# GpSimd modulation path: ordering of the constant memsets and a two-buffer staging pipeline for the remaining `w_mod` columns

A Trainium2 kernel in raw Bass, reviewed for correctness before it was run.

## The reference

~~~python
import jax, jax.numpy as jnp
from jax import lax
import numpy as np
D_MODEL = 1024
BATCH = 1
SEQ = 1024
DEPTH = 1
CTX_LEN = 256
GRID_W = 64
D_MIX = D_MODEL
HEAD_DIM = 64
D_ATTN = D_MIX // 2
N_Q_HEADS = D_ATTN // HEAD_DIM
N_KV_HEADS = 2
Q_PER_KV = N_Q_HEADS // N_KV_HEADS
D_KV = N_KV_HEADS * HEAD_DIM
D_LRU = D_MIX - D_ATTN
LRU_BLOCKS = 8
LRU_BLOCK = D_LRU // LRU_BLOCKS
CONV_W = 4
CONV_PAD_LEFT = 2
RG_C = 8.0
ROPE_THETA = 10000.0
ROPE_FREQS = HEAD_DIM // 4
Q_BLOCK = 128
D_IN = D_ATTN + 2 * D_KV + 2 * D_LRU
PEER_HEADS = 8
PEER_NKEYS = 128
PEER_N = PEER_NKEYS * PEER_NKEYS
PEER_DKEY = 256
PEER_TOPK = 16
PEER_CHUNK = 128
N_MOD = 6
EPS = 1e-6
kernel_name = "hybrid_rglru_gqa_peer_prefix_dit"
def rmsnorm(x, g):
    x32 = x.astype(jnp.float32)
    y = x32 * lax.rsqrt(jnp.mean(x32 * x32, axis=-1, keepdims=True) + EPS)
    return (y * g.astype(jnp.float32)).astype(x.dtype)
def modulate(h, shift, scale):
    return h * (1.0 + scale) + shift
def split_heads(t, n):
    return t.reshape(t.shape[:-1] + (n, HEAD_DIM))
def group_q(q):
    return q.reshape(q.shape[:2] + (N_KV_HEADS, Q_PER_KV, HEAD_DIM))
def axial_rope(x, row, col):
    inv = ROPE_THETA ** (-jnp.arange(ROPE_FREQS, dtype=jnp.float32) / ROPE_FREQS)
    ang = jnp.stack([row.astype(jnp.float32)[:, None] * inv,
                     col.astype(jnp.float32)[:, None] * inv], axis=1)
    cos = jnp.cos(ang)[None, :, None].astype(x.dtype)
    sin = jnp.sin(ang)[None, :, None].astype(x.dtype)
    xp = x.reshape(x.shape[:-1] + (2, 2, ROPE_FREQS))
    x1, x2 = xp[..., 0, :], xp[..., 1, :]
    out = jnp.stack([x1 * cos - x2 * sin, x1 * sin + x2 * cos], axis=-2)
    return out.reshape(x.shape)
def attend(q, k, v):
    s = jnp.einsum('bqkgd,bskd->bkgqs', q, k).astype(jnp.float32) * (HEAD_DIM ** -0.5)
    p = jax.nn.softmax(s, axis=-1).astype(v.dtype)
    return jnp.einsum('bkgqs,bskd->bqkgd', p, v)
def latent_attention(q, k_all, v_all):
    B, T = q.shape[:2]
    nb = T // Q_BLOCK
    qb = jnp.moveaxis(q.reshape(B, nb, Q_BLOCK, N_KV_HEADS, Q_PER_KV, HEAD_DIM), 1, 0)
    ob = lax.map(lambda qq: attend(qq, k_all, v_all), qb)
    return jnp.moveaxis(ob, 0, 1).reshape(B, T, D_ATTN)
def dwconv(x, w, b):
    T = x.shape[1]
    xp = jnp.pad(x, ((0, 0), (CONV_PAD_LEFT, CONV_W - 1 - CONV_PAD_LEFT), (0, 0)))
    return sum(xp[:, j:j + T] * w[j] for j in range(CONV_W)) + b
def rglru_coeffs(x, wa, ba, wi, bi, lam):
    xb = x.reshape(x.shape[:2] + (LRU_BLOCKS, LRU_BLOCK))
    r = jax.nn.sigmoid(jnp.einsum('btni,nij->btnj', xb, wa).reshape(x.shape) + ba)
    i = jax.nn.sigmoid(jnp.einsum('btni,nij->btnj', xb, wi).reshape(x.shape) + bi)
    log_a = -RG_C * r.astype(jnp.float32) * jax.nn.softplus(-lam.astype(jnp.float32))
    a = jnp.exp(log_a)
    b = jnp.sqrt(jnp.maximum(-jnp.expm1(2.0 * log_a), 0.0)) * (i * x).astype(jnp.float32)
    return a, b
def linear_scan(a, b, reverse):
    def combine(l, r):
        return l[0] * r[0], r[0] * l[1] + r[1]
    return lax.associative_scan(combine, (a, b), axis=1, reverse=reverse)[1]
def rglru_bidir(xc, xl, wa, ba, wi, bi, lam):
    yc, yl = 0.0, 0.0
    for d, reverse in ((0, False), (1, True)):
        ac, bc = rglru_coeffs(xc, wa[d], ba[d], wi[d], bi[d], lam[d])
        hc = linear_scan(ac, bc, reverse)
        h0 = hc[:, 0] if reverse else hc[:, -1]
        al, bl = rglru_coeffs(xl, wa[d], ba[d], wi[d], bi[d], lam[d])
        edge = -1 if reverse else 0
        bl = bl.at[:, edge].add(al[:, edge] * h0)
        hl = linear_scan(al, bl, reverse)
        yc = yc + hc
        yl = yl + hl
    return yc.astype(xc.dtype), yl.astype(xl.dtype)
def peer(h, wq, subkeys, u, v):
    shp = h.shape
    chunks = h.reshape(-1, PEER_CHUNK, D_MODEL)
    def one(xc):
        q = (xc @ wq).reshape(PEER_CHUNK, PEER_HEADS, 2, PEER_DKEY // 2)
        s = jnp.einsum('nhpd,hpkd->nhpk', q, subkeys).astype(jnp.float32)
        s1, i1 = lax.top_k(s[:, :, 0], PEER_TOPK)
        s2, i2 = lax.top_k(s[:, :, 1], PEER_TOPK)
        cand_s = (s1[..., :, None] + s2[..., None, :]).reshape(PEER_CHUNK, PEER_HEADS, PEER_TOPK * PEER_TOPK)
        cand_i = (i1[..., :, None] * PEER_NKEYS + i2[..., None, :]).reshape(PEER_CHUNK, PEER_HEADS, PEER_TOPK * PEER_TOPK)
        top_s, pos = lax.top_k(cand_s, PEER_TOPK)
        idx = jnp.take_along_axis(cand_i, pos, axis=-1)
        g = jax.nn.softmax(top_s, axis=-1).astype(xc.dtype)
        act = jax.nn.gelu(jnp.einsum('nhkd,nd->nhk', u[idx], xc))
        return jnp.einsum('nhk,nhkd->nd', g * act, v[idx])
    return lax.map(one, chunks).reshape(shp)
def setup_inputs(seed: int = 0) -> dict:
    key = jax.random.key(seed)
    ks = jax.random.split(key, 26)
    f32 = jnp.float32
    def nrm(k, shape, scale):
        return jax.random.normal(k, shape, f32) * scale
    def gain(k, n):
        return 1.0 + 0.02 * jax.random.normal(k, (DEPTH, n), f32)
    a0 = jax.random.uniform(ks[25], (DEPTH, 2, D_LRU), f32, 0.9, 0.999)
    rg_lambda = jnp.log(a0) - jnp.log1p(-a0)
    return {
        "x": nrm(ks[0], (BATCH, SEQ, D_MODEL), 1.0),
        "c": nrm(ks[1], (BATCH, D_MODEL), 1.0),
        "ctx": nrm(ks[2], (BATCH, CTX_LEN, D_MODEL), 1.0),
        "c_ctx": nrm(ks[3], (D_MODEL,), 1.0),
        "w_mod": nrm(ks[4], (DEPTH, D_MODEL, N_MOD * D_MODEL), 0.5 * D_MODEL ** -0.5),
        "b_mod": nrm(ks[5], (DEPTH, N_MOD * D_MODEL), 0.01),
        "g_pre_mix": gain(ks[6], D_MODEL),
        "g_post_mix": gain(ks[7], D_MODEL),
        "g_pre_ffn": gain(ks[8], D_MODEL),
        "g_post_ffn": gain(ks[9], D_MODEL),
        "w_in": nrm(ks[10], (DEPTH, D_MODEL, D_IN), D_MODEL ** -0.5),
        "q_norm_g": gain(ks[11], HEAD_DIM),
        "k_norm_g": gain(ks[12], HEAD_DIM),
        "conv_w": nrm(ks[13], (DEPTH, CONV_W, D_LRU), CONV_W ** -0.5),
        "conv_b": nrm(ks[14], (DEPTH, D_LRU), 0.01),
        "rg_wa": nrm(ks[15], (DEPTH, 2, LRU_BLOCKS, LRU_BLOCK, LRU_BLOCK), LRU_BLOCK ** -0.5),
        "rg_ba": nrm(ks[16], (DEPTH, 2, D_LRU), 0.01),
        "rg_wi": nrm(ks[17], (DEPTH, 2, LRU_BLOCKS, LRU_BLOCK, LRU_BLOCK), LRU_BLOCK ** -0.5),
        "rg_bi": nrm(ks[18], (DEPTH, 2, D_LRU), 0.01),
        "rg_lambda": rg_lambda,
        "w_out": nrm(ks[19], (DEPTH, D_MIX, D_MODEL), D_MIX ** -0.5),
        "peer_wq": nrm(ks[20], (DEPTH, D_MODEL, PEER_HEADS * PEER_DKEY), D_MODEL ** -0.5),
        "peer_subkeys": nrm(ks[21], (DEPTH, PEER_HEADS, 2, PEER_NKEYS, PEER_DKEY // 2), (PEER_DKEY // 2) ** -0.5),
        "peer_u": nrm(ks[22], (DEPTH, PEER_N, D_MODEL), D_MODEL ** -0.5),
        "peer_v": nrm(ks[23], (DEPTH, PEER_N, D_MODEL), D_MODEL ** -0.5),
    }
def reference(x, c, ctx, c_ctx, w_mod, b_mod, g_pre_mix, g_post_mix, g_pre_ffn, g_post_ffn,
              w_in, q_norm_g, k_norm_g, conv_w, conv_b, rg_wa, rg_ba, rg_wi, rg_bi, rg_lambda,
              w_out, peer_wq, peer_subkeys, peer_u, peer_v):
    B, T, _ = x.shape
    C = ctx.shape[1]
    ROWS = T // GRID_W
    row = jnp.repeat(jnp.arange(ROWS, dtype=jnp.int32), GRID_W)
    col = jnp.tile(jnp.arange(GRID_W, dtype=jnp.int32), ROWS)
    silu_c = jax.nn.silu(c)
    silu_cc = jax.nn.silu(c_ctx)
    cuts = [D_ATTN, D_ATTN + D_KV, D_ATTN + 2 * D_KV, D_ATTN + 2 * D_KV + D_LRU]
    for l in range(DEPTH):
        last = l == DEPTH - 1
        mod_x = (silu_c @ w_mod[l] + b_mod[l]).reshape(B, N_MOD, 1, D_MODEL)
        mod_c = (silu_cc @ w_mod[l] + b_mod[l]).reshape(N_MOD, 1, D_MODEL)
        sh1, sc1, g1, sh2, sc2, g2 = (mod_x[:, i] for i in range(N_MOD))
        csh1, csc1, cg1, csh2, csc2, cg2 = (mod_c[i] for i in range(N_MOD))
        px = modulate(rmsnorm(x, g_pre_mix[l]), sh1, sc1) @ w_in[l]
        pc = modulate(rmsnorm(ctx, g_pre_mix[l]), csh1, csc1) @ w_in[l]
        qx, kx, vx, lx, zx = jnp.split(px, cuts, axis=-1)
        qc, kc, vc, lc, zc = jnp.split(pc, cuts, axis=-1)
        qx = axial_rope(rmsnorm(split_heads(qx, N_Q_HEADS), q_norm_g[l]), row, col)
        kx = axial_rope(rmsnorm(split_heads(kx, N_KV_HEADS), k_norm_g[l]), row, col)
        kc = rmsnorm(split_heads(kc, N_KV_HEADS), k_norm_g[l])
        vc = split_heads(vc, N_KV_HEADS)
        k_all = jnp.concatenate([kc, kx], axis=1)
        v_all = jnp.concatenate([vc, split_heads(vx, N_KV_HEADS)], axis=1)
        attn_x = latent_attention(group_q(qx), k_all, v_all)
        yc, yl = rglru_bidir(dwconv(lc, conv_w[l], conv_b[l]), dwconv(lx, conv_w[l], conv_b[l]),
                             rg_wa[l], rg_ba[l], rg_wi[l], rg_bi[l], rg_lambda[l])
        lru_x = yl * jax.nn.gelu(zx)
        mix_x = jnp.concatenate([attn_x, lru_x], axis=-1) @ w_out[l]
        x_mid = x + g1 * rmsnorm(mix_x, g_post_mix[l])
        if not last:
            qc = rmsnorm(split_heads(qc, N_Q_HEADS), q_norm_g[l])
            attn_c = attend(group_q(qc), kc, vc).reshape(B, C, D_ATTN)
            lru_c = yc * jax.nn.gelu(zc)
            mix_c = jnp.concatenate([attn_c, lru_c], axis=-1) @ w_out[l]
            ctx = ctx + cg1 * rmsnorm(mix_c, g_post_mix[l])
            hc2 = modulate(rmsnorm(ctx, g_pre_ffn[l]), csh2, csc2)
            ctx = ctx + cg2 * rmsnorm(peer(hc2, peer_wq[l], peer_subkeys[l], peer_u[l], peer_v[l]), g_post_ffn[l])
        hx2 = modulate(rmsnorm(x_mid, g_pre_ffn[l]), sh2, sc2)
        ffn_x = peer(hx2, peer_wq[l], peer_subkeys[l], peer_u[l], peer_v[l])
        x = x_mid + g2 * rmsnorm(ffn_x, g_post_ffn[l])
    return x
_drawn_inputs = setup_inputs
def setup_inputs(seed=0):
    import zlib
    import numpy as np
    out = dict(_drawn_inputs(seed))
    spreads = {}
    factors = {'g_post_ffn': 8.0, 'q_norm_g': 8.0, 'k_norm_g': 8.0, 'rg_ba': 8.0, 'rg_bi': 6.926}
    for name, (base, spread) in spreads.items():
        noise = np.random.default_rng([zlib.crc32(name.encode()), seed]).standard_normal(out[name].shape)
        drawn = base * np.exp(spread * noise) if base else spread * noise
        out[name] = __import__('jax').numpy.asarray(drawn.astype(out[name].dtype))
    for name, factor in factors.items():
        out[name] = (out[name] * factor).astype(out[name].dtype)
    return out
~~~

## The kernel before

This version failed with a data race:

~~~text
RaceCondition: Serialization hazard (Pool instruction with Q7 core 0 writing SBUF partitions 32-47 then Pool instruction with Q7 core 2 writing SBUF partitions 32-47): the earlier instruction is Pool instruction #14 and engine Pool is only synchronized with Pool instructions through #13 when the current instruction issues; two Q7 cores both reading, or both writing, the same 16 SBUF partitions at the same time can corrupt data and hang the Pool engine (seen on trn2 hardware). Make the Pool engine wait for the earlier instruction's completion before it issues the current one.
Earlier instruction:
I-232 :  PL Memset wait:S[pool_chain]>=3 out=[dt.float32@one_a2_set+32:[[1, 1], [1, 1]]] mode=Const constant=1065353216 
Current instruction:
I-233 :  PL Memset out=[dt.float32@rows_set:[[1024, 128], [1, 1024]]] mode=Const constant=1065353216  update:S[rows_ready]++1
~~~

Parts that the change does not touch are left out, as marked.

~~~python
from contextlib import ExitStack
import numpy as np
import concourse.bass as bass
from concourse import mybir
ALU = mybir.AluOpType
ACT = mybir.ActivationFunctionType
AX = mybir.AxisListType.X
F32 = mybir.dt.float32
U32 = mybir.dt.uint32
P = 128
D = 1024
KT = D // P
SEQ, CTX = 1024, 256
GRID_W = 64
NX, NC_ = SEQ // P, CTX // P
NTOK = NX + NC_
HD = 64
NQ, NKV = 8, 2
D_ATTN = NQ * HD
D_KV = NKV * HD
D_LRU = 512
LF = D_LRU // P
D_IN = D_ATTN + 2 * D_KV + 2 * D_LRU
QKV = D_ATTN + 2 * D_KV
CONV_W, PADL = 4, 2
GAP = 3
XLW = PADL + CTX + GAP + SEQ + 1
LW = CTX + GAP + SEQ
RG_C = 8.0
KEYS = CTX + SEQ
PH, NK, DK = 8, 128, 128
TOPK = 16
SLOTS = PH * TOPK
HALF_SLOTS = SLOTS // 2
RING = 8
QUADS, QP = 4, 32
SELS = 8
EPS = 1e-6
NEG = -3.0e38
GELU_C, GELU_K = 0.044715, 0.7978845608028654
ATT_T = 3 * NQ
STRIDE = 2 * SLOTS
LEAD, TAIL = 60, 4
RUN = 4
MIXED = 3 * (SLOTS - TAIL - LEAD)
IDX_CUT = 32
G2_AT, TURN = 30, 56
HEAD_EVERY, FIRST_T = 4, 3
OUT_AT, ROWS_AT, HXT_AT, Q_AT = 35, 43, 46, 48
QT_AT, S_AT = (56, 61), (58, 63)
COLS_AHEAD = 8
IN_LOOP = (2, 5, 8, 8)
IN_FIRST = (11, 11, 11, 7)
MIX_AT, XM_AT = 83, 88
class Chain:
    def __init__(self, eng, sem):
        self.eng, self.sem, self.k = eng, sem, 0
    def step(self, ins):
        self.k += 1
        return ins.then_inc(self.sem, 1)
    def sync(self):
        self.eng.wait_ge(self.sem, self.k)
    def link(self, ins):
        self.step(ins)
        self.sync()
    def link_alone(self, ins, passed):
        self.link(ins)
        self.eng.sem_inc(passed, 1)
def layer(nc, t):
    with ExitStack() as ctx:
        def sb(name, shape, dt=F32):
            return ctx.enter_context(nc.sbuf_tensor(name, shape, dt))
        def sem(name):
            return ctx.enter_context(nc.semaphore(name))
        ident = sb("ident", [P, P])
        wbig = sb("wbig", [P, KT * 2048])
        KVL, ZQ = KT * (2 * D_KV + D_LRU), KT * 512
        w_kvl = wbig[:, 0:KVL].rearrange("p (t n) -> p t n", t=KT)
        w_q = wbig[:, KVL:KVL + ZQ].rearrange("p (t n) -> p t n", t=KT)
        w_z = wbig[:, KVL + ZQ:KVL + 2 * ZQ].rearrange("p (t n) -> p t n", t=KT)
        bd = wbig[:, KVL + 2 * ZQ:KVL + 2 * ZQ + 16 * P].rearrange("p (j n) -> p j n", j=16)
        wq = wbig[:, :].rearrange("p (t n) -> p t n", t=KT)
        skT = sb("skT", [P, 2 * PH, NK])
        kT = sb("kT", [P, NKV, KEYS])
        v = sb("v", [P, NTOK, D_KV])
        rows = sb("rows", [P, D])
        G1, A2, B2, G2 = (32 * i for i in range(4))
        one_a2 = sb("one_a2", [P, 1])
        modc = sb("modc", [P, 4, KT])
        gcol = sb("gcol", [P, KT])
        iota16 = sb("iota16", [P, TOPK])
        small = sb("small", [P, 64])
        convw = sb("convw", [P, LF, CONV_W])
        convb = sb("convb", [P, LF])
        lrub = sb("lrub", [P, 2, 2, LF])
        lam = sb("lam", [P, 2, LF])
        lt = sb("lt", [P, 5, 2 * LF])
        lruk = sb("lruk", [P, 2 * LF])
        ARENA = 28752
        arena = sb("arena", [P, ARENA])
        at = [0]
        def view(n, *dims):
            assert at[0] + n <= ARENA, at[0] + n
            a = arena[:, at[0]:at[0] + n]
            at[0] += n
            if dims:
                names = "abcd"[:len(dims)]
                a = a.rearrange("p (%s) -> p %s" % (" ".join(names), " ".join(names)),
                                **dict(zip(names, dims)))
            return a
        XL = view(LF * XLW, LF, XLW)
        Z = view(LF * SEQ, LF, SEQ)
        lru_at = at[0]
        xp = view(2 * D, 2, D)
        hT = view(KT * 2 * P, KT, 2 * P)
        cosr = view(NTOK * HD, NTOK, HD)
        sinr = view(NTOK * HD, NTOK, HD)
        tabs = view(4 * NTOK * HD, 4, NTOK, HD)
        gq = view(2 * HD, 2, HD)
        early_at = at[0]
        qk = view(640)
        rot = view(768)
        swp = view(640)
        junk = view(D)
        stage_at = at[0]
        staged = view(4 * 512, 4, 512)
        at[0] = lru_at
        cu0 = view(LW)
        tr, ti, av, bv = (view(2 * LW, 2, LW) for _ in range(4))
        hf0 = view(LW)
        hb = view(LW)
        assert at[0] >= stage_at + 4 * 512
        ones = view(P)
        csil = view(2 * KT, 2, KT)
        zt_at = at[0]
        zt = view(SEQ)
        at[0] = zt_at
        qst = view(4 * P)
        def cu(f):
            return cu0 if f == 0 else XL[:, f - 1, 0:LW]
        def hf(f):
            return cu0 if f % 2 else hf0
        at[0] = 0
        wm_lo = view(4 * 2048, 4, 2048)
        wm_hi = wbig[:, KVL:KVL + 4 * 2048].rearrange("p (t n) -> p t n", t=4)
        at[0] = early_at
        bmod = view(2 * D)
        at[0] = stage_at
        rowm = view(512)
        ccol = view(2 * KT, 2, KT)
        sil32 = view(KT * QP, KT, QP)
        def wm(kt):
            return (wm_lo, wm_hi)[kt // 4][:, kt % 4, :]
        ATT_AT = ARENA - 4096
        at[0] = ATT_AT
        acc = view(8 * 512, 8, 512)
        at[0] = ATT_AT
        pr = view(KEYS)
        pT = view(KEYS, NTOK, P)
        qc = view(4 * P, 4, P)
        lc = view(4 * P, 4, P)
        att = view(4 * P, 4, P)
        at[0] = 0
        wo = view(KT * D, KT, D)
        ring = view(RING * D, RING, D)
        xm_new, xm_next, xm_cur, hx_new = (view(D) for _ in range(4))
        mix = pr[:, 0:D]
        sq = pT.rearrange("p t n -> p (t n)")[:, 0:D]
        hxT = view(KT * P, KT, P)
        sel = view(SELS * QP, SELS, QP)
        hot = view(2 * QP)
        wT = view(P)
        idxf = view(P)
        ff = hxT.rearrange("p t n -> p (t n)")
        act_, gx, wt, gate, top = (view(SLOTS) for _ in range(5))
        cand = view(TOPK * TOPK)
        cnd2 = view(TOPK * TOPK)
        tv = view(2 * TOPK, 2, TOPK)
        pabu = cand[:, 0:P].bitcast(U32).rearrange("p (a h k) -> p a h k", a=2, h=4)
        selv = cand[:, P:2 * P].rearrange("p (a h k) -> p a h k", a=2, h=4)
        q_tok = pr[:, 0:D]
        q_T = pT[:, 0:8, :]
        oneh = mix.rearrange("p (h k a) -> p h k a", h=4, k=TOPK)
        ixu = sb("ixu", [P, PH, 2, TOPK], U32)
        posu = sb("posu", [P, PH, TOPK], U32)
        idx_new = sb("idx_new", [P, SLOTS], U32)
        idx_u = sb("idx_u", [P, SLOTS], U32)
        idx_t, idx_v = view(P).bitcast(U32), view(P).bitcast(U32)
        assert at[0] <= ATT_AT
        psum = ctx.enter_context(nc.psum_tensor("psum", [P, 8 * 512], F32))
        def bank(b, n=1):
            return psum[:, 512 * b:512 * (b + n)]
        hx_cur = bank(6, 2)
        ffn = bank(4, 2)
        wT_ps = bank(4)[:, 0:P]
        idxT_ps = bank(2)[:, 0:P]
        def score_at(n):
            return 512 * 3 if isinstance(n, int) and n == 0 else 0
        def first_pv(h):
            return bank(6 + h % 2)[0:64, 2 * P:3 * P]
        def similar(u, i):
            return bank(2 * u + i // 4)[:, (i % 4) * NK:(i % 4 + 1) * NK]
        def u_place(c, j):
            if isinstance(c, int) and c == 0:
                return j
            return SLOTS + LEAD + 3 * RUN * (j // (2 * RUN)) + j % (2 * RUN) - STRIDE
        def v_place(c, j):
            if j < LEAD or isinstance(c, int) and c == NX - 1:
                return SLOTS + j
            if j < SLOTS - TAIL:
                return SLOTS + LEAD + 3 * RUN * ((j - LEAD) // RUN) + 2 * RUN + (j - LEAD) % RUN
            return SLOTS + LEAD + MIXED + j - (SLOTS - TAIL)
        def landed(eng, c, place):
            r = place % RING
            eng.wait_ge(got[r], c * (16 * STRIDE // RING) + 16 * (place // RING + 1))
            return r
        q_scr = nc.dram_tensor("q_scr", (NX, P, 4 * P), F32, kind="Internal").ap()
        l_scr = nc.dram_tensor("l_scr", (LF, P, SEQ), F32, kind="Internal").ap()
        S = {n: sem(n) for n in (
            "consts_made", "vec_chain", "act_chain", "pool_chain", "c_loaded", "bmod_loaded", "gcol_loaded",
            "gains_loaded", "wm_loaded0", "wm_loaded1", "wm_loaded2", "wm_loaded3", "wm_used", "sub_loaded",
            "rows_ready", "acc_zeroed", "acc_loaded", "staged_in", "mod_summed", "mod_rows", "mod_out",
            "silu_ready", "tanh_c", "g1_ready", "a2_ready", "b2_ready", "g2_ready",
            "modT_ready", "row_out", "modc_ready", "kvl_loaded", "w_q_loaded", "w_z_loaded", "x_loaded", "x_sq",
            "x_var", "x_sd", "xn_ready", "xT_first", "xT_ready", "hT_vec", "hT_act", "qkv_ready", "lru_ready",
            "z_ready", "lz_out", "qk_sq", "qk_var", "qk_sd", "rot_ready", "qkT_ready", "q_staged",
            "ff_free", "s_used", "k_staged", "q_stored", "tab_loaded", "lruw_loaded", "bd_zeroed", "bd_loaded",
            "xl_padded", "conv_done", "gates_r", "gates_i", "r_out", "i_out", "lru_a", "lru_m", "lru_i", "lru_s",
            "lru_free", "lru_out", "lc_first", "lru_stored", "z_sq", "z_tanh", "z_in", "lam_abs", "lam_exp",
            "lruk_ready", "wq_loaded", "wq_last", "wo_loaded",
            "q_loaded", "l_loaded", "xc_loaded", "scores_ready", "negmax_ready", "probs_ready", "probs_normed",
            "pt_ready", "pt_out", "pv_ready", "att_ready", "out_half", "mix_sq", "mix_var", "mix_sd",
            "xm_ready", "xm_sq", "xm_var", "xm_sd", "hx_ready", "hxT_ready", "hxT_out", "q_ready",
            "q_out", "qT_ready", "qT_out", "s_ready",  "gate_in", "gate_exp",
            "top_passed", "idx_ready", "xm_moved", "idx_taken", "idxT_ready", "idxT_copied", "idxT_taken", "hot_made", "u_opened",
            "v_opened", "u_used", "v_used",
            "gelu_in", "gelu_tanh", "w_ready", "wT_ready", "sel_ready", "ffn_ready", "ffn_sq", "ffn_var",
            "ffn_sd", "ffn_out",  "out_ready", "out_stored")}
        got = [sem(f"got{r}") for r in range(RING)]
        block = ctx.enter_context(nc.Block())
        def wait(eng, name, val):
            if isinstance(val, int) and val <= 0:
                return
            eng.wait_ge(S[name], val)
        @block.sync
        def _(sp):
            for i, name in enumerate(("c", "c_ctx")):
                sp.dma_start(ccol[:, i, :], t[name].rearrange("(p t) -> p t", p=P)).then_inc(S["c_loaded"], 16)
            sp.dma_start(bmod[0:1, :], t["b_mod"][:, 0:2 * D]).then_inc(S["bmod_loaded"], 16)
            wmv = t["w_mod"].rearrange("(p t) n -> p t n", p=P)
            for i in range(4):
                dst = (wm_lo, wm_hi)[i // 2][:, 2 * (i % 2):2 * (i % 2) + 2, :]
                sp.dma_start(dst, wmv[:, 2 * i:2 * i + 2, 0:2 * D]).then_inc(S["wm_loaded%d" % i], 16)
                if i == 0:
                    sp.dma_start(xp, t["xin"][0:2].rearrange("t p d -> p t d")).then_inc(S["x_loaded"], 16)
            sp.dma_start(gcol[:, :], t["g_pre_mix"]).then_inc(S["gcol_loaded"], 16)
            w_inv = t["w_in"].rearrange("(t p) n -> p t n", p=P)
            sp.dma_start(w_kvl, w_inv[:, :, D_ATTN:QKV + D_LRU]).then_inc(S["kvl_loaded"], 16)
            sp.dma_start(cosr, t["cos"]).then_inc(S["tab_loaded"], 16)
            sp.dma_start(sinr, t["sin"]).then_inc(S["tab_loaded"], 16)
            for i, name in enumerate(("q_norm_g", "k_norm_g")):
                sp.dma_start(gq[:, i, :], t[name].broadcast_to([P, HD])).then_inc(S["tab_loaded"], 16)
            def load_x_pair(m):
                sp.wait_ge(S["xT_ready"], m)
                sp.dma_start(xp, t["xin"][2 * m:2 * m + 2].rearrange("t p d -> p t d")).then_inc(S["x_loaded"], 16)
            load_x_pair(1)
            sp.wait_ge(S["wm_used"], 1)
            sp.dma_start(w_q, w_inv[:, :, 0:D_ATTN]).then_inc(S["w_q_loaded"], 16)
            sp.dma_start(w_z, w_inv[:, :, QKV + D_LRU:D_IN]).then_inc(S["w_z_loaded"], 16)
            for dst, name in ((lrub, "lru_bias"), (lam, "rg_lambda"), (convw, "conv_w"), (convb, "conv_b")):
                sp.dma_start(dst[:], t[name]).then_inc(S["lruw_loaded"], 16)
            sp.wait_ge(S["acc_zeroed"], 1)
            sp.dma_start(acc[0:1, :, :], t["b_mod"][:, 2 * D:6 * D].rearrange("o (i n) -> o i n", i=8))\
                .then_inc(S["acc_loaded"], 16)
            sp.wait_ge(S["rows_ready"], 1)
            for g, name in ((G1, "g_post_mix"), (A2, "g_pre_ffn"), (G2, "g_post_ffn")):
                sp.dma_start(rows[g:g + 1, :], t[name]).then_inc(S["gains_loaded"], 16)
            sp.wait_ge(S["bd_zeroed"], 1)
            for d in range(2):
                for g, w in enumerate(("rg_wa", "rg_wi")):
                    for b in range(2):
                        j = (2 * d + g) * LF
                        sp.dma_start(bd[64 * b:64 * b + 64, j:j + LF, 64 * b:64 * b + 64],
                                     t[w][d, b::2].rearrange("f i j -> i f j")).then_inc(S["bd_loaded"], 16)
            sp.dma_start(skT[:], t["subkeys"]).then_inc(S["sub_loaded"], 16)
            def store_q(x):
                sp.wait_ge(S["q_staged"], x + 1)
                sp.dma_start(q_scr[x], qst).then_inc(S["q_stored"], 16)
            load_x_pair(2)
            store_q(0)
            load_x_pair(3)
            store_q(1)
            store_q(2)
            load_x_pair(4)
            for x in range(3, NX):
                store_q(x)
            def store_l(f):
                sp.wait_ge(S["lru_out"], f + 1)
                sp.dma_start(l_scr[f], hf(f)[:, CTX + GAP:LW]).then_inc(S["lru_stored"], 16)
            sp.wait_ge(S["mod_rows"], 1)
            sp.wait_ge(S["q_stored"], 16 * NX)
            sp.dma_start(qc, q_scr[0].rearrange("p (j c) -> p j c", j=4)).then_inc(S["q_loaded"], 16)
            wqv = t["wq"].rearrange("(t p) n -> p t n", p=P)
            sp.wait_ge(S["qkv_ready"], NTOK)
            sp.wait_ge(S["lru_ready"], LF * NTOK // 2)
            sp.wait_ge(S["z_ready"], LF * NX // 2)
            sp.dma_start(wq[:, 0:KT - 1, :], wqv[:, 0:KT - 1, :]).then_inc(S["wq_loaded"], 16)
            for f in range(LF - 1):
                store_l(f)
            sp.wait_ge(S["gates_i"], 2 * LF)
            sp.dma_start(wq[:, KT - 1, :], wqv[:, KT - 1, :]).then_inc(S["wq_last"], 16)
            sp.wait_ge(S["lru_i"], 2 * LF)
            sp.dma_start(wo, t["w_out"].rearrange("(t p) n -> p t n", p=P)).then_inc(S["wo_loaded"], 16)
            store_l(LF - 1)
            def load_front(n):
                sp.wait_ge(S["scores_ready"], NQ * n)
                sp.dma_start(qc, q_scr[bass.ds(n, 1)].rearrange("o p (j c) -> (o p) j c", j=4))\
                    .then_inc(S["q_loaded"], 16)
                sp.wait_ge(S["out_half"], 2 * n)
                sp.dma_start(lc, l_scr[:, :, bass.ds(n * P, P)].rearrange("f p c -> p f c"))\
                    .then_inc(S["l_loaded"], 16)
            def load_x(n):
                wait(sp, "xm_moved", n)
                sp.dma_start(xm_new, t["xin"][bass.ds(n + NC_, 1)].rearrange("o p d -> (o p) d"))\
                    .then_inc(S["xc_loaded"], 16)
            def store(c):
                sp.wait_ge(S["out_ready"], c + 1)
                sp.dma_start(t["out"][bass.ds(c, 1)].rearrange("o p d -> (o p) d"), ff)\
                    .then_inc(S["out_stored"], 16)
                sp.wait_ge(S["out_stored"], 16 * c + 16)
                sp.sem_inc(S["ff_free"], 1)
            sp.sem_inc(S["ff_free"], 1)
            load_x(0)
            sp.wait_ge(S["lru_stored"], 16 * LF)
            load_front(1)
            load_x(1)
            load_front(2)
            load_x(2)
            with sp.Fori(0, NX - 3) as k:
                load_front(k + 3)
                store(k)
                load_x(k + 3)
            for c in range(NX - 3, NX):
                store(c)
            sp.wait_ge(S["out_stored"], 16 * NX)
            sp.wait_ge(S["q_stored"], 16 * NX)
            sp.wait_ge(S["lru_stored"], 16 * LF)
        @block.gpsimd
        def _(pool):
            ch = Chain(pool, S["pool_chain"])
            ch.link(nc.gpsimd.memset(ident[:, :], 0.0))
            ch.link(nc.gpsimd.affine_select(out=ident[:, :], in_=ident[:, :], compare_op=ALU.not_equal, fill=1.0,
                                            base=0, pattern=[[-1, P]], channel_multiplier=1))
            nc.gpsimd.memset(sil32, 0.0)
            nc.gpsimd.memset(ones, 1.0).then_inc(S["consts_made"], 1)
            nc.gpsimd.iota(iota16[:, :], pattern=[[1, TOPK]], base=0, channel_multiplier=0,
                           allow_small_or_imprecise_dtypes=True).then_inc(S["consts_made"], 1)
            nc.gpsimd.memset(bd, 0.0).then_inc(S["bd_zeroed"], 1)
            nc.gpsimd.memset(acc, 0.0).then_inc(S["acc_zeroed"], 1)
            ch.link(nc.gpsimd.memset(one_a2[:, :], 0.0))
            nc.gpsimd.memset(one_a2[A2:A2 + 1, :], 1.0)
            nc.gpsimd.memset(rows[:, :], 1.0).then_inc(S["rows_ready"], 1)
            pool.wait_ge(S["wm_used"], 1)
            for lo, hi in ((0, PADL), (PADL + CTX, PADL + CTX + GAP), (XLW - 1, XLW)):
                ins = nc.gpsimd.memset(XL[:, :, lo:hi], 0.0)
            ins.then_inc(S["xl_padded"], 1)
            wml = t["w_mod"].rearrange("(p t) n -> p t n", p=P)
            pool.wait_ge(S["modT_ready"], 1)
            pool.wait_ge(S["acc_loaded"], 16)
            for i in range(16):
                n, t0 = i // 2, 4 * (i % 2)
                pool.dma_start(staged, wml[:, t0:t0 + 4, 512 * (n + 4):512 * (n + 4) + 512])\
                    .then_inc(S["staged_in"], 16)
                pool.wait_ge(S["staged_in"], 16 * (i + 1))
                for kt in range(4):
                    ch.step(nc.gpsimd.tensor_scalar(staged[:, kt, :], staged[:, kt, :],
                                                    csil[:, 0, t0 + kt:t0 + kt + 1], None, ALU.mult))
                ch.sync()
                for kt in range(4):
                    ch.link(nc.gpsimd.tensor_tensor(acc[:, n, :], acc[:, n, :], staged[:, kt, :], ALU.add))
            pool.sem_inc(S["mod_summed"], 1)
            def token(j):
                return QP * (j % QUADS) + j // QUADS
            pool.wait_ge(S["lru_stored"], 16 * LF)
            pool.wait_ge(S["q_stored"], 16 * NX)
            ch.link(nc.gpsimd.memset(hot, 0.0))
            nc.gpsimd.memset(hot[:, QP - 1:QP], 1.0).then_inc(S["hot_made"], 1)
            def gather(table, idx, j, r):
                pool.indirect_dma_start(ring[:, r, :], None, t[table],
                                        bass.IndirectOffsetOnAxis(idx[:, j:j + 1], 0)).then_inc(got[r], 16)
            by_token = "p (q i) -> p q i"
            def u_gather(c, j):
                if j % HALF_SLOTS == 0:
                    pool.wait_ge(S["idx_ready"], 2 * c + j // HALF_SLOTS + 1)
                    pool.sem_inc(S["u_opened"], 1)
                    half = slice(j, j + HALF_SLOTS)
                    ch.link(nc.gpsimd.tensor_copy(idx_u[:, half], idx_new[:, half]))
                    pool.sem_inc(S["idx_taken"], 1)
                freed(c, u_place(c, j))
                gather("u", idx_u, j, u_place(c, j) % RING)
            def v_gather(c, j):
                if j in (0, IDX_CUT):
                    part = slice(0, IDX_CUT // QUADS) if j == 0 else slice(IDX_CUT // QUADS, QP)
                    if j == 0:
                        pool.wait_ge(S["idxT_copied"], c + 1)
                        pool.sem_inc(S["v_opened"], 1)
                    ch.link(nc.gpsimd.tensor_copy(idx_v.rearrange(by_token, q=QUADS)[:, :, part],
                                                  idx_t.rearrange(by_token, q=QUADS)[:, :, part]))
                    if j:
                        pool.sem_inc(S["idxT_taken"], 1)
                freed(c, v_place(c, j))
                gather("v", idx_v, token(j), v_place(c, j) % RING)
            def freed(c, place):
                place -= RING
                first, last = isinstance(c, int) and c == 0, isinstance(c, int) and c == NX - 1
                if first and place < SLOTS:
                    if place >= 0:
                        pool.wait_ge(S["u_used"], place + 1)
                    return
                if place < SLOTS:
                    c, place = c - 1, place + STRIDE
                    last = False
                n = place - SLOTS - LEAD
                if n < 0 or last:
                    pool.wait_ge(S["v_used"], c * SLOTS + LEAD + n + 1)
                elif n >= MIXED:
                    pool.wait_ge(S["v_used"], c * SLOTS + SLOTS - TAIL + n - MIXED + 1)
                elif n % (3 * RUN) >= 2 * RUN:
                    j = LEAD + RUN * (n // (3 * RUN)) + n % (3 * RUN) - 2 * RUN
                    pool.wait_ge(S["v_used"], c * SLOTS + j + 1)
                else:
                    j = 2 * RUN * (n // (3 * RUN)) + n % (3 * RUN)
                    pool.wait_ge(S["u_used"], c * SLOTS + (SLOTS + j + 1))
            def mixed_gathers(c):
                for b in range(0, SLOTS - TAIL - LEAD, RUN):
                    for j in range(2 * b, 2 * b + 2 * RUN):
                        u_gather(c + 1, j)
                    for j in range(LEAD + b, LEAD + b + RUN):
                        v_gather(c, j)
                for j in range(SLOTS - TAIL, SLOTS):
                    v_gather(c, j)
            def lead_gathers(c):
                for j in range(LEAD):
                    v_gather(c, j)
            for j in range(SLOTS):
                u_gather(0, j)
            lead_gathers(0)
            for c in range(NX - 1):
                mixed_gathers(c)
                lead_gathers(c + 1)
            for j in range(LEAD, SLOTS):
                v_gather(NX - 1, j)
        @block.scalar
        def _(act):
            ch = Chain(act, S["act_chain"])
            A = nc.scalar.activation
            act.wait_ge(S["c_loaded"], 32)
            A(csil, ccol, ACT.Tanh, scale=0.5).then_inc(S["tanh_c"], 1)
            def x_norm(m):
                act.wait_ge(S["x_loaded"], 16 * m + 16)
                ch.link(A(junk, xp[:, 0, :], ACT.Square, accum_out=small[:, 0:1]))
                A(junk, xp[:, 1, :], ACT.Square, accum_out=small[:, 1:2]).then_inc(S["x_sq"], 1)
                act.wait_ge(S["x_var"], m + 1)
                A(small[:, 2:4], small[:, 2:4], ACT.Sqrt).then_inc(S["x_sd"], 1)
            def x_mod(m, latent):
                sc_, sh_ = (0, 1) if latent else (2, 3)
                act.wait_ge(S["xT_ready"], m + 1)
                for kt in range(KT):
                    ins = A(hT[:, kt, P:2 * P], psum[:, D + kt * P:D + (kt + 1) * P], ACT.Identity,
                            scale=modc[:, sc_, kt:kt + 1], bias=modc[:, sh_, kt:kt + 1])
                ins.then_inc(S["hT_act"], 1)
            def pair(m, latent, more):
                lo = 0 if latent else D_ATTN
                for tt in range(2):
                    n = 2 * m + tt
                    act.wait_ge(S["qkv_ready"], n + 1)
                    wait(act, "rot_ready", n)
                    A(swp[:, lo:640], psum[:, 2048 + lo:2048 + 640], ACT.Square).then_inc(S["qk_sq"], 1)
                    act.wait_ge(S["qk_var"], n + 1)
                    A(small[:, 16 + lo // HD:26], small[:, 16 + lo // HD:26], ACT.Sqrt).then_inc(S["qk_sd"], 1)
                    if tt == 0 or latent:
                        for f in range(LF):
                            if tt == 0:
                                act.wait_ge(S["lru_ready"], LF * m + f + 1)
                                dst = XL[:, f, bass.ds(m * 256 + (PADL + GAP), 256)] if latent \
                                    else XL[:, f, PADL:PADL + CTX]
                            else:
                                act.wait_ge(S["z_ready"], LF * m - LF + f + 1)
                                dst = Z[:, f, bass.ds(m * 256 - 256, 256)]
                            A(dst, bank(6 + f % 2)[:, 0:256], ACT.Copy).then_inc(S["lz_out"], 1)
# ... lines 491 to 641 left out
            act.wait_ge(S["qkT_ready"], NTOK)
            act.wait_ge(S["mod_out"], 1)
            gate_a(0)
            gate_i(0)
# ... lines 646 to 695 left out
        def _(dve):
            ch = Chain(dve, S["vec_chain"])
            V = nc.vector
# ... lines 699 to 704 left out
            def x_norm(m):
                dve.wait_ge(S["x_sq"], m + 1)
                ch.step(V.tensor_scalar(small[:, 2:4], small[:, 0:2], 1.0 / D, EPS, ALU.mult, ALU.add))
                ch.sync()
                dve.sem_inc(S["x_var"], 1)
                dve.wait_ge(S["x_sd"], m + 1)
                ch.link(V.reciprocal(small[:, 4:6], small[:, 2:4]))
                ch.step(V.tensor_scalar(xp[:, 0, :], xp[:, 0, :], small[:, 4:5], None, ALU.mult))
                V.tensor_scalar(xp[:, 1, :], xp[:, 1, :], small[:, 5:6], None, ALU.mult)\
                    .then_inc(S["xn_ready"], 1)
# ... lines 715 to 721 left out
            def pair(m, latent, more):
                h0 = 0 if latent else NQ
                lo = h0 * HD
                for tt in range(2):
                    n = 2 * m + tt
                    dve.wait_ge(S["qk_sq"], n + 1)
                    ch.step(V.tensor_copy(v[:, bass.ds(n, 1), :].rearrange("p o d -> p (o d)"),
                                          psum[:, 2048 + 640:2048 + 768]))
                    ch.link(V.tensor_reduce(small[:, 16 + h0:26],
# ... lines 731 to 743 left out
                    for i, a, b in parts:
                        k_ = b - a
                        tab = tabs[:, 2 * i + 1, bass.ds(n, 1), :].rearrange("p o d -> p (o d)")
                        for hf_ in range(2):
# ... lines 748 to 750 left out
                            tb = tab.rearrange("p (x s f) -> p x s f", x=2, s=2)[:, :, hf_, :]
                            ch.step(V.tensor_tensor(half_of(swp[:, a * HD:b * HD], hf_),
                                                    half_of(qk[:, a * HD:b * HD], 1 - hf_),
                                                    tb.unsqueeze(1).broadcast_to([P, k_, 2, 16]), ALU.mult))
                    ch.sync()
                    for i, a, b in parts:
                        k_ = b - a
                        q3 = qk[:, a * HD:b * HD].rearrange("p (h d) -> p h d", d=HD)
                        cs = tabs[:, 2 * i, bass.ds(n, 1), :].rearrange("p o d -> p (o d)")
                        ch.step(V.tensor_tensor(q3, q3, cs.unsqueeze(1).broadcast_to([P, k_, HD]), ALU.mult))
                    ch.sync()
                    if latent:
                        ch.step(V.tensor_tensor(rot[:, 0:D_ATTN], qk[:, 0:D_ATTN], swp[:, 0:D_ATTN], ALU.add))
                    for dup in range(2):
                        ch.step(V.tensor_tensor(
                            rot[:, 512:768].rearrange("p (k u d) -> p k u d", k=2, u=2)[:, :, dup, :],
                            qk[:, 512:640].rearrange("p (k d) -> p k d", k=2),
# ... lines 768 to 795 left out
            for i in range(2):
                scale, shift = (modc[:, 2 * i + o, :].rearrange("p (g j) -> p g j", g=2) for o in range(2))
                ch.step(V.scalar_tensor_tensor(scale, cols[:, i, 2:4, :], 1.0,
                                               gcol[:, :].rearrange("p (g j) -> p g j", g=2), ALU.add, ALU.mult))
                ch.link(V.tensor_copy(shift, cols[:, i, 0:2, :]))
# ... lines 801 to 804 left out
            for i in range(2):
                g = gq[:, i, :]
                ch.step(V.tensor_tensor(tabs[:, 2 * i], cosr, g.unsqueeze(1).broadcast_to([P, NTOK, HD]), ALU.mult))
                g4 = g.rearrange("p (x h f) -> p x h f", x=2, h=2)
                for hf_ in range(2):
                    for x_ in range(2):
                        o = 32 * x_ + 16 * hf_
                        ch.step(V.tensor_tensor(tabs[:, 2 * i + 1, :, o:o + 16], sinr[:, :, o:o + 16],
                                                g4[:, x_, 1 - hf_, :].unsqueeze(1).broadcast_to([P, NTOK, 16]),
                                                ALU.mult))
# ... lines 815 to 819 left out
            lb = lrub[:, :, :, :].rearrange("p d g f -> p (d g f)")
            ch.step(V.tensor_scalar(lb, lb, 0.5, None, ALU.mult))
            dve.wait_ge(S["lam_exp"], 1)
            ch.link(V.tensor_scalar(lt[:, 2, :], lt[:, 1, :], 2.0, None, ALU.add))
# ... lines 824 to 843 left out
            def lru_scan(s):
# ... lines 845 to 849 left out
                if d == 0:
                    ch.step(V.memset(a_[:, CTX:CTX + GAP], 1.0))
                    ch.link(V.memset(b_[:, CTX:CTX + GAP], 0.0))
                    wait(dve, "lru_stored", 16 * (f - 1))
# ... lines 854 to 901 left out
            def top16(lists):
                passed = S["top_passed"]
                def each(op, alone=True):
                    for vals, idx, src, scratch in lists:
                        ch.step(op(vals, idx, src, scratch))
                    if alone:
                        ch.sync()
# ... lines 909 to 914 left out
            def retrieve(n, u, between):
# ... lines 916 to 930 left out
                hs = slice(4 * u, 4 * u + 4)
                ch.step(V.tensor_scalar(pabu[:, 0], posu[:, hs, :], 4, None, ALU.logical_shift_right))
                ch.link(V.tensor_scalar(pabu[:, 1], posu[:, hs, :], 15, None, ALU.bitwise_and))
                if u == 0:
# ... lines 935 to 1014 left out
            def none(j):
                pass
            dve.wait_ge(S["mod_rows"], 1)
            dve.wait_ge(S["gains_loaded"], 48)
            V.scalar_tensor_tensor(rows[:, :], bank(6, 2), one_a2[:, 0:1], rows[:, :], ALU.add, ALU.mult)\
                .then_inc(S["mod_out"], 1)
            lru_in(0)
            negmax(0, 0)
# ... lines 1023 to 1076 left out
        def _(pe):
            M = nc.tensor.matmul
            T = nc.tensor.transpose
# ... lines 1080 to 1167 left out
            def mod_sum():
                pe.wait_ge(S["mod_summed"], 1)
                pe.wait_ge(S["lz_out"], LF + 2 * LF * (NTOK // 2 - 1))
                for i in range(2):
                    for g, b in ((G1, 0), (B2, 2), (A2, 4), (G2, 6)):
                        ins = M(bank(6 + i)[g:g + QP, :], lhsT=ones[:, 0:QP], rhs=acc[:, b + i, :],
                                start=True, stop=True)
                ins.then_inc(S["mod_rows"], 1)
            def turn_probs(h, g):
                l = 3 * h + g
                if g == 0:
                    pe.wait_ge(S["probs_normed"], h + 1)
                    if h == 0:
                        pe.wait_ge(S["mod_out"], 1)
                else:
                    wait(pe, "att_ready", h)
# ... lines 1184 to 1240 left out
            def post(n, fill):
# ... lines 1242 to 1265 left out
                pe.wait_ge(S["xm_ready"], n + 1)
                spread(2, A2, "a2_ready")
                spread(0, B2, "b2_ready")
                fill(HXT_AT)
# ... lines 1270 to 1384 left out
def kernel(**inputs):
# ... lines 1386 to 1407 left out
    t = {n: nc.dram_tensor("in_" + n, a.shape, F32, kind="ExternalInput").ap() for n, a in arrays.items()}
    t["out"] = nc.dram_tensor("out", (NX, P, D), F32, kind="ExternalOutput").ap()
# ... lines 1410 to 1414 left out
~~~

## The change

The GpSimd program should wait for the one-partition write into `one_a2` before it issues the full-height memset of `rows`, so that two Q7 cores never write the same sixteen partitions at once. The weighted sum of `w_mod` columns 2048 to 6143 is recut from sixteen four-row pieces into thirty-two two-row pieces. `staged` becomes two halves with one DMA semaphore each, so the next piece loads while the current one is scaled and added into `acc`. The result, the SBUF footprint and the hand-over to TensorE stay the same.

~~~diff
--- before.py
+++ after.py
@@ -122,9 +122,9 @@
         rot = view(768)
         swp = view(640)
         junk = view(D)
         stage_at = at[0]
-        staged = view(4 * 512, 4, 512)
+        staged = view(4 * 512, 2, 2, 512)
         at[0] = lru_at
         cu0 = view(LW)
         tr, ti, av, bv = (view(2 * LW, 2, LW) for _ in range(4))
         hf0 = view(LW)
@@ -218,9 +218,9 @@
         l_scr = nc.dram_tensor("l_scr", (LF, P, SEQ), F32, kind="Internal").ap()
         S = {n: sem(n) for n in (
             "consts_made", "vec_chain", "act_chain", "pool_chain", "c_loaded", "bmod_loaded", "gcol_loaded",
             "gains_loaded", "wm_loaded0", "wm_loaded1", "wm_loaded2", "wm_loaded3", "wm_used", "sub_loaded",
-            "rows_ready", "acc_zeroed", "acc_loaded", "staged_in", "mod_summed", "mod_rows", "mod_out",
+            "rows_ready", "acc_zeroed", "acc_loaded", "staged_in0", "staged_in1", "mod_summed", "mod_rows", "mod_out",
             "silu_ready", "tanh_c", "g1_ready", "a2_ready", "b2_ready", "g2_ready",
             "modT_ready", "row_out", "modc_ready", "kvl_loaded", "w_q_loaded", "w_z_loaded", "x_loaded", "x_sq",
             "x_var", "x_sd", "xn_ready", "xT_first", "xT_ready", "hT_vec", "hT_act", "qkv_ready", "lru_ready",
             "z_ready", "lz_out", "qk_sq", "qk_var", "qk_sd", "rot_ready", "qkT_ready", "q_staged",
@@ -357,28 +357,33 @@
                            allow_small_or_imprecise_dtypes=True).then_inc(S["consts_made"], 1)
             nc.gpsimd.memset(bd, 0.0).then_inc(S["bd_zeroed"], 1)
             nc.gpsimd.memset(acc, 0.0).then_inc(S["acc_zeroed"], 1)
             ch.link(nc.gpsimd.memset(one_a2[:, :], 0.0))
-            nc.gpsimd.memset(one_a2[A2:A2 + 1, :], 1.0)
+            ch.link(nc.gpsimd.memset(one_a2[A2:A2 + 1, :], 1.0))
             nc.gpsimd.memset(rows[:, :], 1.0).then_inc(S["rows_ready"], 1)
             pool.wait_ge(S["wm_used"], 1)
             for lo, hi in ((0, PADL), (PADL + CTX, PADL + CTX + GAP), (XLW - 1, XLW)):
                 ins = nc.gpsimd.memset(XL[:, :, lo:hi], 0.0)
             ins.then_inc(S["xl_padded"], 1)
             wml = t["w_mod"].rearrange("(p t) n -> p t n", p=P)
             pool.wait_ge(S["modT_ready"], 1)
             pool.wait_ge(S["acc_loaded"], 16)
-            for i in range(16):
-                n, t0 = i // 2, 4 * (i % 2)
-                pool.dma_start(staged, wml[:, t0:t0 + 4, 512 * (n + 4):512 * (n + 4) + 512])\
-                    .then_inc(S["staged_in"], 16)
-                pool.wait_ge(S["staged_in"], 16 * (i + 1))
-                for kt in range(4):
-                    ch.step(nc.gpsimd.tensor_scalar(staged[:, kt, :], staged[:, kt, :],
+            def stage(i):
+                n, t0 = i // 4, 2 * (i % 4)
+                pool.dma_start(staged[:, i % 2], wml[:, t0:t0 + 2, 512 * (n + 4):512 * (n + 4) + 512])\
+                    .then_inc(S["staged_in%d" % (i % 2)], 16)
+            stage(0)
+            for i in range(32):
+                n, t0 = i // 4, 2 * (i % 4)
+                if i + 1 < 32:
+                    stage(i + 1)
+                pool.wait_ge(S["staged_in%d" % (i % 2)], 16 * (i // 2 + 1))
+                for kt in range(2):
+                    ch.step(nc.gpsimd.tensor_scalar(staged[:, i % 2, kt], staged[:, i % 2, kt],
                                                     csil[:, 0, t0 + kt:t0 + kt + 1], None, ALU.mult))
                 ch.sync()
-                for kt in range(4):
-                    ch.link(nc.gpsimd.tensor_tensor(acc[:, n, :], acc[:, n, :], staged[:, kt, :], ALU.add))
+                for kt in range(2):
+                    ch.link(nc.gpsimd.tensor_tensor(acc[:, n, :], acc[:, n, :], staged[:, i % 2, kt], ALU.add))
             pool.sem_inc(S["mod_summed"], 1)
             def token(j):
                 return QP * (j % QUADS) + j // QUADS
             pool.wait_ge(S["lru_stored"], 16 * LF)
~~~

## The check

The check is the build for the chip, then a run in the instruction-level simulator with its race detector on. The run must end, and the outputs must be finite and agree with the reference within bounds. The ways it can end:

A. it passes
B. a data race: two accesses to the same memory (SBUF, PSUM or DRAM) that nothing orders, a PSUM bank conflict among them
C. a semaphore race: a wait that different increments can meet, or an increment or clear that is not ordered with a wait and can change what the wait sees
D. deadlock or hang: instructions wait on each other for ever, whether the build finds the cycle, the simulator stops, or the run times out
E. NaN or inf turns up in an output or on the way
F. wrong values: finite, but they differ from the reference by more than the check allows
G. a read of memory that was never written or still holds another tile's data, or an access out of bounds
H. the build refuses the kernel: no space, an operand or instruction that the hardware rules do not allow, or a check of the builder such as low-precision accumulation
I. the chip stops the program with an error

## The review, before the run

**Reported hazard.** The failing pair was `memset(one_a2[A2:A2 + 1, :], 1.0)`, where core 0 writes partition 32, and the full `rows` memset, where core 2 writes partitions 32-47. The first is now inside `ch.link`, so the engine waits on `pool_chain` before issuing `rows`. The other neighbour, the full `one_a2` memset, was already linked. No other GpSimd compute instruction shown starts off partition 0: `XL`, `staged`, `acc`, `hot`, `idx_u` and `idx_v` all span 128 partitions. The same hazard should not reappear. The Trainium skill's GPSIMD page asks for this kind of semaphore wait between cores where a Pool instruction reads partitions that a different core wrote in the preceding one.

**Two halves of `staged`.** `stage(i + 1)` writes half `(i+1)%2`, last used in trip i-1. In that trip the engine waited for the DMA, synced after both `tensor_scalar` steps, and linked both `tensor_tensor` adds. All readers and writers of that half have therefore completed before the new DMA issues. Safe.

**DMA semaphores.** Trip i waits on `staged_in{i%2}` for `16 * (i // 2 + 1)`. Trips 0, 2, 4 wait for 16, 32, 48 on the first semaphore; trips 1, 3, 5 do the same on the second. Each receives 16 DMAs, ending at 256. Only one DMA per semaphore is in flight, so a neighbour's partial increments cannot satisfy a wait. `stage(32)` is never issued.

**Indices.** `n = i // 4` runs 0..7 and `t0` runs 0, 2, 4, 6, so `t0 + kt` covers 0..7 once per chunk. Columns `512 * (n + 4)` run from 2048 to 6144. `w_mod` uses `(p t)` rows and `ccol` uses the same split, so the scalars match. The view `(2, 2, 512)` is still 2048 words, and `staged[:, i % 2, kt]` is `[P, 512]`.

**Aliases of `staged`.**
- The offsets are `stage_at` = 20376 to 22424.
- `rowm`, `ccol` and `sil32` occupy the first 784 words, all in half 0. `wait_ge(S["modT_ready"], 1)` precedes `stage(0)`, and the work behind that signal consumes them.
- `bv`, `hf0` and `hb` also overlap. ScalarE waits for `mod_out` before `gate_a(0)`, and VectorE waits for `mod_rows` before `lru_in(0)`; both follow `mod_summed`.
- `ones` and `csil` lie at 23353 to 23497, outside the staging area.

**`acc`.** It spans 24656 to 28752. It is zeroed, its row 0 is then loaded after `acc_zeroed`, and GpSimd waits for `acc_loaded`. Every add is linked before `sem_inc(S["mod_summed"], 1)`. The overlaying `qc` load waits for `mod_rows`, which the last PE matmul raises.

**PSUM banks 6 and 7.** `mod_sum` waits for `lz_out` = 4 + 8*4 = 36, the full count of ScalarE evacuations. Its four M=32 outputs per bank use separate quadrants, so each `start=True` clears only its own region; the PSUM page puts the zero region at bank by quadrant. All 128 rows are written before VectorE reads them. The first `turn_probs` waits for `mod_out`.

**`one_a2` and `rows` at VectorE.** The link also orders the 1.0 write before `rows_ready`, hence before `gains_loaded`, which VectorE awaits. The result is `(1 + sc2) * g_pre_ffn` on row A2 and plain products elsewhere.

**Deadlock.** `acc_zeroed`, `bd_zeroed` and `rows_ready` are raised before GpSimd's first foreign wait. The staging loop waits only on its own DMAs and chain. The visible sync-queue order closes no cycle.

**Numerics and limits.** Sums stay fp32 with the same order over `kt`. The semaphore list grows by one to about 145 of the 256 on the core, of which some are reserved. The new names replace `staged_in` in every place shown.

**Least trusted place.** The earlier run stopped at the start of the GpSimd program. The chain from `silu_ready` through `modT_ready` to the first staging DMA, and the later `mod_out` hand-over, were not exercised by that run. Parts of both sit in omitted code.

Chances: A 79%, B 8%, C 2%, D 3%, E 1%, F 4%, G 1%, H 1%, I 1%.

Forecast: A

## The result

The version failed with a semaphore race.

~~~text
SemaphoreRace: DVE (I-12820) waits for semaphore $174 lru_stored >= 16, which can be met by SP (I-121) (incremented it to 16) and also by SP (I-123) (incremented it to 32): on hardware the wait may pass after either.
~~~

## The repair

A later version passed the same check. Against the failing version:

~~~diff
--- before.py
+++ after.py
@@ -220,19 +220,19 @@
             "consts_made", "vec_chain", "act_chain", "pool_chain", "c_loaded", "bmod_loaded", "gcol_loaded",
             "gains_loaded", "wm_loaded0", "wm_loaded1", "wm_loaded2", "wm_loaded3", "wm_used", "sub_loaded",
             "rows_ready", "acc_zeroed", "acc_loaded", "staged_in0", "staged_in1", "mod_summed", "mod_rows", "mod_out",
             "silu_ready", "tanh_c", "g1_ready", "a2_ready", "b2_ready", "g2_ready",
             "modT_ready", "row_out", "modc_ready", "kvl_loaded", "w_q_loaded", "w_z_loaded", "x_loaded", "x_sq",
             "x_var", "x_sd", "xn_ready", "xT_first", "xT_ready", "hT_vec", "hT_act", "qkv_ready", "lru_ready",
             "z_ready", "lz_out", "qk_sq", "qk_var", "qk_sd", "rot_ready", "qkT_ready", "q_staged",
             "ff_free", "s_used", "k_staged", "q_stored", "tab_loaded", "lruw_loaded", "bd_zeroed", "bd_loaded",
             "xl_padded", "conv_done", "gates_r", "gates_i", "r_out", "i_out", "lru_a", "lru_m", "lru_i", "lru_s",
-            "lru_free", "lru_out", "lc_first", "lru_stored", "z_sq", "z_tanh", "z_in", "lam_abs", "lam_exp",
+            "lru_free", "lru_out", "lc_first", "lru_stored0", "lru_stored1", "z_sq", "z_tanh", "z_in", "lam_abs", "lam_exp",
             "lruk_ready", "wq_loaded", "wq_last", "wo_loaded",
             "q_loaded", "l_loaded", "xc_loaded", "scores_ready", "negmax_ready", "probs_ready", "probs_normed",
             "pt_ready", "pt_out", "pv_ready", "att_ready", "out_half", "mix_sq", "mix_var", "mix_sd",
             "xm_ready", "xm_sq", "xm_var", "xm_sd", "hx_ready", "hxT_ready", "hxT_out", "q_ready",
             "q_out", "qT_ready", "qT_out", "s_ready",  "gate_in", "gate_exp",
             "top_passed", "idx_ready", "xm_moved", "idx_taken", "idxT_ready", "idxT_copied", "idxT_taken", "hot_made", "u_opened",
             "v_opened", "u_used", "v_used",
             "gelu_in", "gelu_tanh", "w_ready", "wT_ready", "sel_ready", "ffn_ready", "ffn_sq", "ffn_var",
             "ffn_sd", "ffn_out",  "out_ready", "out_stored")}
@@ -290,19 +290,19 @@
             store_q(0)
             load_x_pair(3)
             store_q(1)
             store_q(2)
             load_x_pair(4)
             for x in range(3, NX):
                 store_q(x)
             def store_l(f):
                 sp.wait_ge(S["lru_out"], f + 1)
-                sp.dma_start(l_scr[f], hf(f)[:, CTX + GAP:LW]).then_inc(S["lru_stored"], 16)
+                sp.dma_start(l_scr[f], hf(f)[:, CTX + GAP:LW]).then_inc(S["lru_stored%d" % (f % 2)], 16)
             sp.wait_ge(S["mod_rows"], 1)
             sp.wait_ge(S["q_stored"], 16 * NX)
             sp.dma_start(qc, q_scr[0].rearrange("p (j c) -> p j c", j=4)).then_inc(S["q_loaded"], 16)
             wqv = t["wq"].rearrange("(t p) n -> p t n", p=P)
             sp.wait_ge(S["qkv_ready"], NTOK)
             sp.wait_ge(S["lru_ready"], LF * NTOK // 2)
             sp.wait_ge(S["z_ready"], LF * NX // 2)
             sp.dma_start(wq[:, 0:KT - 1, :], wqv[:, 0:KT - 1, :]).then_inc(S["wq_loaded"], 16)
             for f in range(LF - 1):
@@ -325,32 +325,32 @@
                     .then_inc(S["xc_loaded"], 16)
             def store(c):
                 sp.wait_ge(S["out_ready"], c + 1)
                 sp.dma_start(t["out"][bass.ds(c, 1)].rearrange("o p d -> (o p) d"), ff)\
                     .then_inc(S["out_stored"], 16)
                 sp.wait_ge(S["out_stored"], 16 * c + 16)
                 sp.sem_inc(S["ff_free"], 1)
             sp.sem_inc(S["ff_free"], 1)
             load_x(0)
-            sp.wait_ge(S["lru_stored"], 16 * LF)
+            for i in range(2):
+                sp.wait_ge(S["lru_stored%d" % i], 16 * LF // 2)
             load_front(1)
             load_x(1)
             load_front(2)
             load_x(2)
             with sp.Fori(0, NX - 3) as k:
                 load_front(k + 3)
                 store(k)
                 load_x(k + 3)
             for c in range(NX - 3, NX):
                 store(c)
             sp.wait_ge(S["out_stored"], 16 * NX)
             sp.wait_ge(S["q_stored"], 16 * NX)
-            sp.wait_ge(S["lru_stored"], 16 * LF)
         @block.gpsimd
         def _(pool):
             ch = Chain(pool, S["pool_chain"])
             ch.link(nc.gpsimd.memset(ident[:, :], 0.0))
             ch.link(nc.gpsimd.affine_select(out=ident[:, :], in_=ident[:, :], compare_op=ALU.not_equal, fill=1.0,
                                             base=0, pattern=[[-1, P]], channel_multiplier=1))
             nc.gpsimd.memset(sil32, 0.0)
             nc.gpsimd.memset(ones, 1.0).then_inc(S["consts_made"], 1)
             nc.gpsimd.iota(iota16[:, :], pattern=[[1, TOPK]], base=0, channel_multiplier=0,
@@ -380,19 +380,20 @@
                 for kt in range(2):
                     ch.step(nc.gpsimd.tensor_scalar(staged[:, i % 2, kt], staged[:, i % 2, kt],
                                                     csil[:, 0, t0 + kt:t0 + kt + 1], None, ALU.mult))
                 ch.sync()
                 for kt in range(2):
                     ch.link(nc.gpsimd.tensor_tensor(acc[:, n, :], acc[:, n, :], staged[:, i % 2, kt], ALU.add))
             pool.sem_inc(S["mod_summed"], 1)
             def token(j):
                 return QP * (j % QUADS) + j // QUADS
-            pool.wait_ge(S["lru_stored"], 16 * LF)
+            for i in range(2):
+                pool.wait_ge(S["lru_stored%d" % i], 16 * LF // 2)
             pool.wait_ge(S["q_stored"], 16 * NX)
             ch.link(nc.gpsimd.memset(hot, 0.0))
             nc.gpsimd.memset(hot[:, QP - 1:QP], 1.0).then_inc(S["hot_made"], 1)
             def gather(table, idx, j, r):
                 pool.indirect_dma_start(ring[:, r, :], None, t[table],
                                         bass.IndirectOffsetOnAxis(idx[:, j:j + 1], 0)).then_inc(got[r], 16)
             by_token = "p (q i) -> p q i"
             def u_gather(c, j):
                 if j % HALF_SLOTS == 0:
@@ -849,19 +850,22 @@
             def lru_scan(s):
                 f, d = s // 2, s % 2
                 a_, b_ = av[:, d], bv[:, d]
                 dve.wait_ge(S["lru_s"], s + 1)
                 dve.wait_ge(S["lru_i"], s + 1)
                 ch.link(V.tensor_tensor(b_, b_, ti[:, d], ALU.mult))
                 if d == 0:
                     ch.step(V.memset(a_[:, CTX:CTX + GAP], 1.0))
                     ch.link(V.memset(b_[:, CTX:CTX + GAP], 0.0))
-                    wait(dve, "lru_stored", 16 * (f - 1))
+                    if f == 2:
+                        dve.wait_ge(S["lru_stored0"], 16)
+                    elif f == 3:
+                        dve.wait_ge(S["lru_stored1"], 16)
                     ch.link(V.tensor_tensor_scan(hf(f), a_, b_, 0.0, ALU.mult, ALU.add))
                 else:
                     ch.link(V.tensor_tensor_scan(hb[:, 0:CTX][:, ::-1], a_[:, 0:CTX][:, ::-1],
                                                  b_[:, 0:CTX][:, ::-1], 0.0, ALU.mult, ALU.add))
                     ch.link(V.tensor_tensor_scan(hb[:, lx][:, ::-1], a_[:, lx][:, ::-1], b_[:, lx][:, ::-1],
                                                  hb[:, 0:1], ALU.mult, ALU.add))
                 dve.sem_inc(S["lru_free"], 1)
             def z_in(f):
                 y, zf = hf(f)[:, lx], Z[:, f, :]
~~~

## Which parts matter

Each of these was run through the same check:

- only the part of the repair at lines 347 to 347 (from `sp.wait_ge(S["lru_stored"], 16 * LF)`) of the failing version: failed with a semaphore race, as before

## Why

**The fault lies outside the change.** Three lines, identical before and after the diff, make it:

- SP: `sp.dma_start(l_scr[f], hf(f)[:, CTX + GAP:LW]).then_inc(S["lru_stored"], 16)`, issued from `for f in range(LF - 1):` with no wait on `lru_stored` between trips.
- DVE, in `lru_scan`: `wait(dve, "lru_stored", 16 * (f - 1))`.
- The buffers: `return cu0 if f % 2 else hf0`.

**Counting.** With LF = 4, the DVE wait has the value -16 for f = 0 and 0 for f = 1, and the helper skips both. It is 16 for f = 2 and 32 for f = 3. In the code shown only `store_l` raises `lru_stored`, by 16 each time. The message's increment to 16 is therefore `store_l(0)`, and the increment to 32 is `store_l(1)`. The wait for 16 is the one at f = 2.

**What the wait must mean.** The scan at f = 2 writes `hf(2)`, which is `hf0`. `store_l(0)` reads `hf0`, so the scan needs store 0 in particular to be finished. `store_l(1)` reads `cu0` and starts as soon as `lru_out` reaches 2, so it can be in flight beside store 0. Both stores then add to one counter, and the total does not say which of them has finished. The checker reports this: either DMA can meet the wait.

The wait for 32 at f = 3 has the same form, with stores 1 and 2. The run stopped before any report on it.

**Why it shows only now.** The earlier version stopped at the `rows` memset right behind Pool instruction #14, close to the start of the GpSimd program. The `ch.link` around the `one_a2` write removed that report, and the run then got as far as the LRU scan. The `staged` pipeline is unchanged in the version that passes, so it is not the cause. Whether the earlier version would have failed here too was not run, but these lines are the same in it.

**What cures it.** The repair splits the counter by the same parity as the buffer: `.then_inc(S["lru_stored%d" % (f % 2)], 16)`. At f = 2, DVE waits for `lru_stored0` >= 16. Stores 0 and 2 share that semaphore, but store 2 sends the result of the scan that sits behind this wait, so only store 0 can have counted. At f = 3 the same holds for `lru_stored1` with stores 1 and 3. The wait now names the store that must finish, so this removes the fault itself.

The other edits follow from the rename. SP before `load_front(1)`, and GpSimd before `hot`, now wait for `16 * LF // 2` = 32 on each semaphore. The old wait for 64 on one semaphore was already unambiguous, because it needs every increment of all four stores.

Deleting the last `sp.wait_ge(S["lru_stored"], 16 * LF)` has nothing to do with the cure. Applied alone, it failed with the same semaphore race. It is harmless, since SP has already waited for all four stores earlier.

**Not settled.** The line that raises `lru_out` is left out. That store 1 can start before the DVE wait passes rests on the tool message. The remaining edits were run only together.

## On a chip

Yes, it could do harm: the Trainium skill's page "DMA: Bandwidth & Descriptors" says that up to 16 engines each post their own +1, and that two DMAs in flight on one semaphore can satisfy a wait before the first has landed. Fifteen engines done with store 0, one of them also done with store 1, already make 16 while the sixteenth may still be reading `hf0`; the scan at f = 2 would then overwrite it and `l_scr[0]` would hold wrong values. This rests on that page and the code; no chip run is shown.

## The review in hindsight

The review's forecast of A was wrong, with 2% on the letter that came. It had the right test in hand: "Only one DMA per semaphore is in flight, so a neighbour's partial increments cannot satisfy a wait." It applied that test to `staged_in0` and `staged_in1` only, and never mentioned `lru_stored`.

It also observed that "The earlier run stopped at the start of the GpSimd program." It then named as untested only the chain through `modT_ready` and the `mod_out` hand-over. In fact nearly the whole kernel after that point was unproven by that run, and of the unchanged code there the review did not examine the LRU stores.

The visible lines were enough to raise the suspicion. `store_l` puts four DMAs on one semaphore and the loop has no completion wait. `wait(dve, "lru_stored", 16 * (f - 1))` gives 16 at f = 2, a partial total, and `hf` alternates two buffers, which exists to let one store overlap the next piece of work. Asking which stores may be in flight at that wait points to stores 0 and 1.

Its account of the Pool fix and of the staging pipeline agrees with the runs: neither was reported, and both stand unchanged in the version that passes.

## What to carry to other kernels

When the earlier failure came early in the run, the unchanged code after it was not tested by that run, so review it as closely as the diff. For each DMA semaphore, list the waits on a partial total and ask whether a second DMA on that semaphore can be in flight by then. If it can, give each buffer of the rotation its own semaphore, and check that the buffer's next DMA cannot be issued before the wait on the last one has passed; a wait on the full total of all increments may stay, once per semaphore.
